# A change to a kernel

A Trainium2 kernel in raw Bass. Each change is traced through the code before it is run; then its result is given, and at the end why.

## The inputs

From the reference program:

~~~python
D_MODEL = 1024
BATCH = 1
SEQ = 1024
DEPTH = 1
DEC_BATCH = 8
DEC_SEQ = 8
PAST_LEN = 4096
PAGE_SIZE = 128
FOX_HEADS = 8
FOX_HEAD_DIM = 64
FOX_WIDTH = FOX_HEADS * FOX_HEAD_DIM
FOX_SCALE = FOX_HEAD_DIM ** -0.5
Q_BLOCK = 128
GLA_HEADS = 4
GLA_DK = D_MODEL // 2 // GLA_HEADS
GLA_DV = D_MODEL // GLA_HEADS
GLA_KW = GLA_HEADS * GLA_DK
GLA_VW = GLA_HEADS * GLA_DV
GLA_RANK = 16
GLA_TAU = 16.0
GLA_CHUNK = 64
EPS = 1e-6
SPLIT_SIZES = (FOX_WIDTH, FOX_WIDTH, FOX_WIDTH, FOX_HEADS, FOX_WIDTH,
               GLA_KW, GLA_KW, GLA_VW, GLA_RANK, GLA_VW,
               D_MODEL, D_MODEL)
SPLIT_POINTS = tuple(int(v) for v in np.cumsum(SPLIT_SIZES)[:-1])
D_IN = int(sum(SPLIT_SIZES))
kernel_name = "fox_gla_parallel_gated_decoder_step"
_drawn_inputs = setup_inputs
def setup_inputs(seed: int = 0) -> dict:
    key = jax.random.key(seed)
    ks = jax.random.split(key, 20)
    n_pages = PAST_LEN // PAGE_SIZE
    n_used = DEC_BATCH * n_pages
    n_phys = n_used + n_used // 4
    f32 = jnp.float32
    nrm = jax.random.normal
    x_prompt = nrm(ks[0], (BATCH, SEQ, D_MODEL), f32)
    x_sample = nrm(ks[1], (DEC_BATCH, DEC_SEQ, D_MODEL), f32)
    cache_k = nrm(ks[2], (DEPTH, n_phys, PAGE_SIZE, FOX_HEADS, FOX_HEAD_DIM), f32)
    cache_v = nrm(ks[3], (DEPTH, n_phys, PAGE_SIZE, FOX_HEADS, FOX_HEAD_DIM), f32)
    cache_logf = jax.nn.log_sigmoid(5.0 + 1.5 * nrm(ks[4], (DEPTH, n_phys, PAGE_SIZE, FOX_HEADS), f32))
    state_gla = 0.5 * nrm(ks[5], (DEPTH, DEC_BATCH, GLA_HEADS, GLA_DK, GLA_DV), f32)
    page_table = jax.random.permutation(ks[6], n_phys)[:n_used].reshape(DEC_BATCH, n_pages).astype(jnp.int32)
    ln_g = 1.0 + 0.05 * nrm(ks[7], (DEPTH, D_MODEL), f32)
    w_in = nrm(ks[8], (DEPTH, D_MODEL, D_IN), f32) * D_MODEL ** -0.5
    fox_b_f = 3.0 + 3.0 * jax.random.uniform(ks[9], (DEPTH, FOX_HEADS), f32)
    q_norm_g = 1.0 + 0.05 * nrm(ks[10], (DEPTH, FOX_HEAD_DIM), f32)
    k_norm_g = 1.0 + 0.05 * nrm(ks[11], (DEPTH, FOX_HEAD_DIM), f32)
    gla_w_a2 = nrm(ks[12], (DEPTH, GLA_RANK, GLA_KW), f32) * GLA_RANK ** -0.5
    gla_b_a = 0.1 * nrm(ks[13], (DEPTH, GLA_KW), f32)
    gla_norm_g = 1.0 + 0.05 * nrm(ks[14], (DEPTH, GLA_DV), f32)
    w_up_a = nrm(ks[15], (DEPTH, FOX_WIDTH, D_MODEL), f32) * FOX_WIDTH ** -0.5
    w_up_b = nrm(ks[16], (DEPTH, GLA_VW, D_MODEL), f32) * GLA_VW ** -0.5
    w_out = nrm(ks[17], (DEPTH, D_MODEL, D_MODEL), f32) * D_MODEL ** -0.5
    return {"x_prompt": x_prompt, "x_sample": x_sample, "cache_k": cache_k, "cache_v": cache_v,
            "cache_logf": cache_logf, "state_gla": state_gla, "page_table": page_table,
            "ln_g": ln_g, "w_in": w_in, "fox_b_f": fox_b_f, "q_norm_g": q_norm_g, "k_norm_g": k_norm_g,
            "gla_w_a2": gla_w_a2, "gla_b_a": gla_b_a, "gla_norm_g": gla_norm_g,
            "w_up_a": w_up_a, "w_up_b": w_up_b, "w_out": w_out}
def setup_inputs(seed=0):
    import zlib
    import numpy as np
    out = dict(_drawn_inputs(seed))
    spreads = {}
    factors = {'cache_logf': 6.767, 'q_norm_g': 8.0, 'gla_norm_g': 3.796}
    for name, (base, spread) in spreads.items():
        noise = np.random.default_rng([zlib.crc32(name.encode()), seed]).standard_normal(out[name].shape)
        drawn = base * np.exp(spread * noise) if base else spread * noise
        out[name] = __import__('jax').numpy.asarray(drawn.astype(out[name].dtype))
    for name, factor in factors.items():
        out[name] = (out[name] * factor).astype(out[name].dtype)
    return out
~~~

## The kernel

This version passes the check below. Parts that the changes do not touch are left out, as marked.

~~~python
from contextlib import ExitStack
import numpy as np
import concourse.bass as bass
from concourse import mybir
F32 = mybir.dt.float32
F32R = mybir.dt.float32r
I32 = mybir.dt.int32
ALU = mybir.AluOpType
ACT = mybir.ActivationFunctionType
AX_X = mybir.AxisListType.X
ds = bass.ds
P = 128
D = 1024
SEQ = 1024
# ... lines 15 to 21 left out
NHP = H // 2
GH, DK, DV = 4, 128, 256
# ... lines 24 to 35 left out
TT = SEQ // P
# ... lines 37 to 75 left out
def upto(i, per, k, base=0):
    return i * per + (base + max(k, 0) + 1)
# ... lines 78 to 80 left out
def sigmoid_act(act, wait, inc, z, g, split=False):
# ... lines 82 to 102 left out
        bank = [psum[:, n * 512:(n + 1) * 512] for n in range(8)]
# ... lines 104 to 137 left out
        before = nc.snapshot_sems()
# ... lines 139 to 145 left out
class WeightStream:
    def __init__(self, sem, dram, sources, raw, hi, lo, h_hi, h_lo, bank):
        self.dram, self.sources, self.raw, self.hi, self.lo = dram, sources, raw, hi, lo
        self.h_hi, self.h_lo, self.bank = h_hi, h_lo, bank
# ... lines 150 to 153 left out
        self.projected = sem("w_projected")
        self.z_read = sem("z_read")
    def phase(self, base, ring, joined=False, early=()):
        self.base, self.ring, self.joined = base, ring, joined
# ... lines 158 to 176 left out
    def load(self, sp, n):
        k = self.base + n + 2
# ... lines 179 to 183 left out
    def split_hi(self, act, n):
        k = self.base + n + 1
        act.wait_ge(self.loaded, 16 * k)
        act.wait_ge(self.projected, 1 + (self.at(n - 1, 2) + 1 if n else 3 * self.base))
        act.activation(self.hi[:, k % 2], self.raw[:], ACT.Copy).then_inc(self.hi_set, 1)
    def split_lo(self, dve, n):
        k = self.base + n + 1
# ... lines 191 to 193 left out
    def at(self, n, c):
        return self.early.get((n, c), 3 * (self.base + n) + c)
# ... lines 196 to 199 left out
    def project(self, pe, n, c, ks=range(KT_)):
        t0, w = CHUNKS[c]
        s = (self.base + n) % 2
        if ks[0] == 0:
            before = self.at(n, c) + 1 - len(self.ring)
            pe.wait_ge(self.lo_set, 1 + self.base + n + 1)
            pe.wait_ge(self.z_read, 1 + max(before, 0 if self.joined else 3 * self.base))
# ... lines 207 to 213 left out
V, K, Q, G = range(4)
FOX_PARTS = 4
FOX_LIFTED = ("vt", "kt", "nm", "pt", "pv", "lf", "ff", "lt")
def fox_tiles():
    return [(n, i) for i in range(NHP) for n in (V, K, Q, G)] + [("m", x) for x in range(GATES_IN_FOX)]
EARLY = [(n, c) for c in range(3) for n in range(2)]
def chunk_order():
    return EARLY + [(n, c) for n in range(2, len(fox_tiles())) for c in range(3)]
def projection_steps():
    out, after = [], {}
    tiles, order = fox_tiles(), chunk_order()
    at = {chunk: k for k, chunk in enumerate(order)}
    def later(k, part, *steps):
        after.setdefault((k, part), []).extend(steps)
    for c in range(3):
        later(at[1, c], FOX_PARTS - 1, (("ff", c), 4.2))
    for k, (n, c) in enumerate(order):
        kind, i = tiles[n]
        if kind in (K, Q):
            e = 3 * (kind - K) + c
            later(k, FOX_PARTS - 1, (("sq", n, c), 0))
            later(k + 1, 0, (("nm", i, e), 0.65))
            later(k + 1, 1, (("evac", n, c), 0))
        else:
            later(k + 1, 0, (("evac", n, c), 0))
        if kind in (G, "m"):
            later(k + 1, 1, (("ev_y", n, c), 0))
            later(k + 1, 2, (("ev_z", n, c), 0))
    for n, (kind, i) in enumerate(tiles):
        for p in range(3):
            if kind == V:
                later(at[n, 2] + 1, p + 1, (("vt", i, p), 0.45))
            if kind == K:
                later(at[n, 2] + 2, p + 1, (("kt", i, p), 0.45))
    q = at[Q, 0]
    for part, name in enumerate(("fa", "fe", "fl")):
        later(q, part + 1, ((name,), 0))
    later(q + 1, 1, (("lt",), 0.7))
    later(q + 1, 2, (("cbc", 0), 0))
    for k, (n, c) in enumerate(order):
        for part in range(FOX_PARTS):
            out.append((("z", n, c, part), 1.05))
            out += after.pop((k, part), [])
    for key in sorted(after):
        out += after[key]
    return out
def input_steps(proj):
    steps = [("xs", 0)]
    def tile(t):
        return ([("xs", t + 1)] if t < TT else []) + [("xt", t), ("xh", t)]
    for t in range(3):
        steps += tile(t)
    steps += [("ws", 0), ("ws", 1)]
    for c in range(2):
        k = next(k for k, (step, _) in enumerate(proj) if step == ("z", 0, c + 1, 0))
        group, proj = [step for step, _ in proj[:k]], proj[k:]
        for j in range(3):
            steps += tile(3 * c + 3 + j) + group[j * len(group) // 3:(j + 1) * len(group) // 3]
# ... lines 272 to 278 stand in the diff
        return [(("ex", i, t, hh), 0)]
    def turn(t, g, hh):
# ... lines 281 to 287 stand in the diff
        if t >= 4:
            out += turn(t, 1, 0) + exp(t + 1, 0) + turn(t, 1, 1)
        else:
            out += exp(t + 1, 0)
        out += largest(t + 1, 1) + [(("inv", i, t), 0)]
        if t:
            out += weigh(t - 1)
        out += exp(t + 1, 1)
    t = TT - 1
    out += turn(t, 0, 0) + turn(t, 0, 1) + turn(t, 1, 0) + turn(t, 1, 1) + [(("inv", i, t), 0)] + weigh(t - 1)
    return out + [(("cbc", i + 1), 0)] + weigh(t)
def fox_order():
    steps, proj = input_steps(projection_steps())
# ... lines 301 to 307 stand in the diff
        fill, proj = proj[:k], proj[k:]
        own = attention_steps(i)
        if i >= NHP - 2:
            g = i - (NHP - 2)
            own = own[:30] + [(("lfscan", g, h), 0) for h in range(H)] + own[30:36] + [(("lf", g), 0.2)] + own[36:]
        total, work = sum(c for _, c in fill), sum(c for _, c in own)
        done = placed = 0.0
        for s, cost in own:
            steps.append(s)
            done += cost * total / work
            while fill and placed + fill[0][1] <= done + 0.3:
                placed += fill[0][1]
                steps.append(fill.pop(0)[0])
        steps += [s for s, _ in fill]
        steps.append(("end", i))
    return steps
def build_fox(nc, ins, outs, scratch, gates, sem, sb, psum, bank, con, vec, cc, vv, epsb, gq8, stream, os_fm, q_s, k_s, newb, glr):
    with ExitStack() as ctx:
        v_fm = sb(ctx, "v_fm", [P, NT])
        k_fm = sb(ctx, "k_fm", [P, 2, NT])
        sq = sb(ctx, "sq", [P, 2, 384])
        inv = sb(ctx, "inv", [P, 2, 384])
        nmin = sb(ctx, "nmin", [P, 2, 2])
        den = sb(ctx, "den", [P, 2, 2])
        rden = sb(ctx, "rden", [P, 2, 2])
        suffix = sb(ctx, "suffix", [P, H])
        one = sb(ctx, "one", [P, 1])
        with ExitStack() as early:
            x_in = sb(early, "x_in", [P, TT + 1, D])
            hn = [sb(early, f"hn{s}", [P, D]) for s in range(2)]
            junk = sb(early, "x_junk", [P, D])
            w_second = sb(early, "w_second", [P, KT_, P])
            hg = [sb(early, f"hg{s}", [P, 4, P]) for s in range(2)]
            stat = sb(early, "x_stat", [P, 2, 4])
            w_gate = sb(early, "w_gate", [P, KT_, 48])
            w_gate_hi = sb(early, "w_gate_hi", [P, KT_, 48], F32R)
            w_gate_lo = sb(early, "w_gate_lo", [P, KT_, 48], F32R)
            ffx = sb(early, "ffx", [H, NT])
            ffa = sb(early, "ffa", [H, NT])
            logf = sb(early, "logf", [H, NT])
            cum = sb(early, "cum", [H, NT])
            ncum = sb(early, "ncum", [H, SEQ])
            lft = sb(early, "logf_tok", [P, TT + 1, H])
        v_tok = sb(ctx, "v_tok", [P, 2, TT + 1, P])
        k_tok = sb(ctx, "k_tok", [P, TT + 1, P])
        q_fm = sb(ctx, "q_fm", [P, 2, SEQ])
        cbc = sb(ctx, "cbc", [P, 2, SEQ])
        lfp = sb(ctx, "lfp", [P, 2, PAGE * H])
        prob = [sb(ctx, f"prob{s}", [P, 2, SEQ]) for s in range(2)]
        prob_t = [sb(ctx, f"prob_t{s}", [P, 2, TT, P]) for s in range(2)]
        ofox = sb(ctx, "ofox", [P, 2, SEQ])
        lfc = sb(ctx, "lfc", [P, H, PAGE])
        eg = sb(ctx, "eg", [P, 384])
# ... lines 361 to 370 left out
        logf_set, cum_set, lf_tok, a_stored = (sem(n) for n in ("logf_set", "cum_set", "lf_tok", "a_stored"))
        xp = ins["x_prompt"].rearrange("a l d -> (a l) d")
        xs = ins["x_sample"].rearrange("b l d -> (b l) d")
        def rows_of(t):
            return P if t < TT else NSAMP
        names = ("squared norm_ln norm_inv ks_kept g_abs g_exp g_ln g_y g_sig m_abs m_exp m_ln m_y m_sig s_mm s_masked s_read "
                 "exp_set pv_mm rden_set o_scaled o_gated").split()
        S = {n: sem("f_" + n) for n in names}
        lifted, lift_act, lift_dve = sem("f_lifted"), sem("f_lift_act"), sem("f_lift_dve")
        cbc_in, v_stored, k_stored, pg_in, later_in, m_out = (sem(n) for n in ("cbc_in", "v_stored", "k_stored", "pg_in", "later_in", "f_m_out"))
        lf_in = [sem(f"lf_in{g}") for g in range(2)]
        of_stored = [sem(f"of_stored{s}") for s in range(2)]
        one_set, page_cum, bias_set, fin_in, newb_set, b_stored = (sem(n) for n in
            ("one_set", "page_cum", "bias_set", "fin_in", "newb_set", "b_stored"))
        gq_set = sem("gq_set")
        SPLITS = {(n, 0 if n > 1 else 2, 1) for n in range(1, 4 * NHP + GATES_IN_FOX)}
        stream.phase(0, (0, 1), early=EARLY)
        steps = fox_order()
        tiles = fox_tiles()
        kp = outs["k_p"].rearrange("a b (t p) h d -> p (a b t) (h d)", p=P)
        vp = outs["v_p"].rearrange("a b (t p) h d -> p (a b t) (h d)", p=P)
        ks = outs["k_s"].rearrange("a b t h d -> (a b t) (h d)")
        vs = outs["v_s"].rearrange("a b t h d -> (a b t) (h d)")
        heads = [slice(hh * HD, (hh + 1) * HD) for hh in range(2)]
        def W(eng, name, i, per, k):
            eng.wait_ge(S[name], upto(i, per, k))
        def inc(m, name):
            m.then_inc(S[name], 1)
        def run(eng, handlers):
            for st in steps:
                if st[0] in handlers:
                    handlers[st[0]](*st[1:])
        def copier(st):
            if st[0] in ("pv", "lf", "ff", "lt"):
                return "dve"
            return ("dve", "act")[st[4]] if st[0] == "pt" else "act"
        lift_of, copies = {}, {"act": 0, "dve": 0}
        for st in steps:
            if st[0] in FOX_LIFTED:
                by = copier(st)
                copies[by] += 1
                lift_of[st] = (len(lift_of), by, copies[by])
        lift_at = list(lift_of)
        def lift_bank(*st):
            return bank[6 + lift_of[st][0] % 2]
        def wait_copied(eng, *st):
            n, by, count = lift_of[st]
            eng.wait_ge(lift_act if by == "act" else lift_dve, 1 + count)
        def wait_bank(eng, *st):
            n = lift_of[st][0]
            if n >= 2:
                wait_copied(eng, *lift_at[n - 2])
        def wait_lifted(eng, *st):
# ... lines 424 to 429 stand in the diff
            W(eng, "pv_mm", i, TT, t - 1)
            copy(prob_t[hh][:, t % 2, 4 * g:k1, :], lift_bank("pt", i, t, g, hh)[:, 0:(k1 - 4 * g) * P]
                 .rearrange("p (k q) -> p k q", q=P)).then_inc(sig, 1)
        with nc.Block() as block:
            @block.sync
            def _(sp):
                def x_load(t):
                    n = rows_of(t)
                    sp.dma_start(x_in[0:n, t, :], xp[t * P:(t + 1) * P, :] if n == P else xs).then_inc(x_loaded[t], 16)
                x_load(0)
                sp.dma_start(con[:], ins["const"][:, 0:NCONST]).then_inc(const_in, 16)
                sp.dma_start(vec[:], ins["vecs"]).then_inc(const_in, 16)
                x_load(1)
                x_load(2)
                stream.load_first(sp, w_second)
                sp.wait_ge(wg_zero, 1)
                sp.dma_start(w_gate[:, :, 0:H], ins["w_ff"]).then_inc(wg_in, 16)
                sp.dma_start(w_gate[:, :, 32:32 + RANK], ins["w_lr"]).then_inc(wg_in, 16)
                for t in range(3, TT + 1):
                    x_load(t)
                def logf_out():
                    sp.wait_ge(lf_tok, 2)
                    sp.dma_start(outs["logf_p"].rearrange("(t p) h -> p t h", p=P), lft[:, 0:TT, :]).then_inc(a_stored, 16)
                    sp.dma_start(outs["logf_s"], lft[0:NSAMP, TT, :]).then_inc(a_stored, 16)
                def cum_out():
                    sp.wait_ge(cum_set, 3)
                    sp.dma_start(scratch["ncum"], ncum[:]).then_inc(a_stored, 16)
                    sp.dma_start(scratch["cum_s"], cum[:, SEQ:NT]).then_inc(a_stored, 16)
                def new_bias():
                    for h in range(H):
                        for half in range(2):
                            r0 = head_row(h, half)
                            sp.dma_start(newb[r0:r0 + TS, :], scratch["cum_s"][h:h + 1, :].to_broadcast([TS, NSAMP]))\
                              .then_inc(fin_in, 16)
                def bias_rows(i):
                    if i == NHP:
                        return
                    if i == 0:
                        sp.wait_ge(a_stored, 4 * 16)
                    W(sp, "s_read", i, 2 * TT, 0)
                    for hh in range(2):
                        sp.dma_start(cbc[:, hh, :], scratch["ncum"][2 * i + hh:2 * i + hh + 1, :].to_broadcast([P, SEQ])).then_inc(cbc_in, 16)
                def z(n, c, part):
                    if c == 1 and part == 1:
                        stream.load(sp, n)
                def v_store(i, p):
                    if p == 2:
                        wait_copied(sp, "vt", i, 2)
                        sp.dma_start(vp[:, :, i * P:(i + 1) * P], v_tok[:, i % 2, 0:TT, :]).then_inc(v_stored, 16)
                        sp.dma_start(vs[:, i * P:(i + 1) * P], v_tok[0:NSAMP, i % 2, TT, :]).then_inc(v_stored, 16)
# ... lines 480 to 530 left out
            def _(act):
# ... lines 532 to 562 left out
                def copy_out(tok, b, p):
                    if p < 2:
                        return copied(tok[:, 4 * p:4 * p + 4, :], b.rearrange("p (t c) -> p t c", t=4))
                    return copied(tok[0:NSAMP, TT, :], b[0:NSAMP, 0:P])
                def v_out(i, p):
                    wait_lifted(act, "vt", i, p)
                    if i == 0 and p == 0:
                        act.wait_ge(x_turned, 1 + 2 * (TT + 1))
                    if p == 0 and i >= 2:
                        act.wait_ge(v_stored, 32 * i)
                        W(act, "pv_mm", i - 1, TT, 0)
                    copy_out(v_tok[:, i % 2], lift_bank("vt", i, p), p).then_inc(lift_act, 1)
                def k_out(i, p):
                    wait_lifted(act, "kt", i, p)
                    if p == 0 and i:
                        act.wait_ge(k_stored, 32 * i)
                    copy_out(k_tok, lift_bank("kt", i, p), p).then_inc(lift_act, 1)
                    if p == 2:
                        wait_z(act, i, K, 2)
                        inc(copied(k_s[:, i:i + 1, :], k_fm[:, i % 2, SEQ:NT].unsqueeze(1)), "ks_kept")
                def z(n, c, part):
                    if (n, c, part) in SPLITS:
                        stream.split_hi(act, n)
                def square(n, c):
                    kind, i = tiles[n]
                    e = 3 * (kind - K) + c
                    w = CHUNKS[c][1]
                    act.wait_ge(stream.projected, stream.chunk(n, c))
                    if e >= 2:
                        wait_lifted(act, "nm", i, e - 2)
                    elif i:
                        wait_lifted(act, "nm", i - 1, e + 4)
                    inc(act.activation(sq[:, e % 2, 0:w], stream.bank_of(n, c), ACT.Square), "squared")
                def norm(i, e):
                    w = CHUNKS[e % 3][1]
                    wait_lifted(act, "nm", i, e)
                    if 6 * i + e >= 2:
                        x, y = divmod(6 * i + e - 2, 6)
                        wait_z(act, x, K + y // 3, y % 3)
                    act.activation(inv[:, e % 2, 0:w], lift_bank("nm", i, e)[:, 0:w], ACT.Ln, bias=epsb[:], scale=1.0 / HD)\
                       .then_inc(lift_act, 1)
                    wait_copied(act, "nm", i, e)
                    inc(act.activation(inv[:, e % 2, 0:w], inv[:, e % 2, 0:w], ACT.Exp, scale=-0.5), "norm_inv")
                def evac(n, c):
                    kind, i = tiles[n]
                    w = CHUNKS[c][1]
                    zb = stream.bank_of(n, c)
                    if kind == G:
                        act.wait_ge(stream.projected, stream.chunk(n, c))
                        if c:
                            wait_z(act, i, G, c - 1)
                        elif i:
                            wait_z(act, i - 1, G, 2)
                        sigmoid_act(act, lambda name: W(act, name, i, 3, c + 1), inc, zb, eg[:, 0:w], split=True)
                    if kind == "m":
                        act.wait_ge(stream.projected, stream.chunk(n, c))
                        if 3 * i + c:
                            act.wait_ge(m_out, 16 * (3 * i + c))
                        sigmoid_act(act, lambda name: W(act, "m" + name[1:], i, 3, c + 1), lambda m, name: inc(m, "m" + name[1:]),
                                    zb, tm[:, 0:w], split=True)
                def ev_y(n, c):
                    kind, i = tiles[n]
                    w = CHUNKS[c][1]
                    if kind == "m":
                        sigmoid_act_end(act, lambda name: W(act, "m" + name[1:], i, 3, c + 1), lambda m, name: inc(m, "m" + name[1:]), tm[:, 0:w])
                    else:
                        sigmoid_act_end(act, lambda name: W(act, name, i, 3, c + 1), inc, eg[:, 0:w])
                def exp(i, t, hh):
                    W(act, "s_read", i, 2 * TT, 2 * t + hh + 1)
                    W(act, "rden_set", i, TT, t - 1)
                    p = prob[hh][:, t % 2, 0:(t + 1) * P]
                    inc(act.activation(p, p, ACT.Exp, bias=nmin[:, t % 2, hh:hh + 1], scale=-1.0,
                                       accum_out=den[:, t % 2, hh:hh + 1]), "exp_set")
                def turned(i, t, g, hh):
                    if hh == 1:
                        copy_pt(act, copied, lift_act, i, t, g, hh)
                run(act, {"xs": stats, "xh": high, "ws": split_first, "fe": ff_exps, "vt": v_out, "kt": k_out, "z": z, "sq": square, "nm": norm, "evac": evac, "ev_y": ev_y, "ex": exp, "pt": turned})
            @block.vector
            def _(dve):
                opened(dve, lift_dve, x_scaled, x_gained, *(S[n] for n in ("g_y", "m_y", "s_masked", "s_read", "rden_set", "o_scaled", "o_gated")))
                T = dve.tensor_tensor
                stream.open_dve(dve)
                dve.wait_ge(const_in, 32)
                dve.tensor_scalar(gq8[:], vv("gq"), HD ** -0.5, None, ALU.mult).then_inc(gq_set, 1)
                def scale(t):
                    n, s = rows_of(t), t % 2
                    dve.wait_ge(rms_inv, 1 + t + 1)
                    dve.wait_ge(x_turned, 1 + max(2 * (t - 1), 0))
                    dve.tensor_scalar(hn[s][0:n, :], x_in[0:n, t, :], stat[0:n, s, 2:3], None, ALU.mult).then_inc(x_scaled, 1)
                def gain(t):
                    n, s = rows_of(t), t % 2
                    for g in range(2):
                        dve.wait_ge(x_turned, 1 + 2 * t + g + 1)
                        if t:
                            dve.wait_ge(h_lo_set, 2 * (t - 1) + g + 1)
                        by = vv("ln_g", P, 4 * g, 4).unsqueeze(2).to_broadcast([P, 4, n])
                        T(hg[g][:, :, 0:n], bank[2 + 2 * s + g].rearrange("p (k t) -> p k t", k=4)[:, :, 0:n], by, ALU.mult).then_inc(x_gained, 1)
                def split_first(g):
                    stream.split_lo_first(dve, g, w_second)
                    if g:
                        dve.wait_ge(wg_hi, 1)
                        T(w_gate_lo[:], w_gate[:], w_gate_hi[:].bitcast(F32), ALU.subtract).then_inc(wg_lo, 1)
                def ff_out(c):
                    t0, w = CHUNKS[c]
                    b = lift_bank("ff", c)
                    wait_lifted(dve, "ff", c)
# ... lines 669 to 695 left out
                def evac(n, c):
                    kind, i = tiles[n]
                    t0, w = CHUNKS[c]
                    wp = min(w, SEQ - t0)
                    zb = stream.bank_of(n, c)
                    if kind == V:
                        dve.wait_ge(stream.projected, stream.chunk(n, c))
                        if i and c == 0:
                            wait_lifted(dve, "vt", i - 1, 2)
                        dve.tensor_copy(v_fm[:, t0:t0 + w], zb).then_inc(stream.z_read, 1)
                    if kind in (K, Q):
                        e = 3 * (kind - K) + c
                        r = inv[:, e % 2, 0:w]
                        W(dve, "norm_inv", i, 6, e + 1)
                        if i >= 2 and c == 0:
                            W(dve, "s_mm", i - 1, TT, 0)
                    if kind == K:
                        if c == 0 and i:
                            W(dve, "ks_kept", i, 1, 0)
                        dve.scalar_tensor_tensor(out=k_fm[:, i % 2, t0:t0 + w], in0=zb, scalar=vv("gk"), in1=r, op0=ALU.mult,
                                                 op1=ALU.mult).then_inc(stream.z_read, 1)
                    if kind == Q:
                        if i == 0 and c == 0:
                            dve.wait_ge(gq_set, 1)
                            dve.wait_ge(x_turned, 1 + 2 * (TT + 1))
                        if c == 2:
                            dve.scalar_tensor_tensor(out=q_s[:, i:i + 1, :], in0=zb[:, LASTP:].unsqueeze(1), scalar=gq8[:],
                                                     in1=r[:, LASTP:].unsqueeze(1), op0=ALU.mult, op1=ALU.mult)
                        dve.scalar_tensor_tensor(out=q_fm[:, i % 2, t0:t0 + wp], in0=zb[:, 0:wp], scalar=gq8[:], in1=r[:, 0:wp],
                                                 op0=ALU.mult, op1=ALU.mult).then_inc(stream.z_read, 1)
                def ev_y(n, c):
                    kind, i = tiles[n]
                    w = CHUNKS[c][1]
                    zb = stream.bank_of(n, c)
                    if kind == "m":
                        sigmoid_dve(dve, lambda name: W(dve, "m" + name[1:], i, 3, c + 1), lambda m, name: inc(m, "m" + name[1:]), zb, tm[:, 0:w])
                        W(dve, "m_y", i, 3, c + 1)
                        dve.sem_inc(stream.z_read, 1)
                    else:
                        sigmoid_dve(dve, lambda name: W(dve, name, i, 3, c + 1), inc, zb, eg[:, 0:w])
                def ev_z(n, c):
                    kind, i = tiles[n]
                    t0, w = CHUNKS[c]
                    wp = min(w, SEQ - t0)
                    zb = stream.bank_of(n, c)
                    if kind == G:
                        sig = eg[:, 0:w]
                        W(dve, "g_sig", i, 3, c + 1)
                        if i == 0 and c == 0:
                            dve.wait_ge(a_stored, 4 * 16)
                        if i >= 2:
                            dve.wait_ge(of_stored[i % 2], 16 * (i // 2))
                        if c == 2:
# ... lines 749 to 755 stand in the diff
                    inc(T(diag, diag, cc("causal"), ALU.add), "s_masked")
                    W(dve, "s_masked", i, 2 * TT, 2 * t + hh + 1)
                    if t == 0:
                        dve.wait_ge(cbc_in, i * 32 + 32)
                    stream.pass_waits(dve)
                    inc(dve.tensor_tensor_reduce(out=prob[hh][:, t % 2, 0:n], in0=psum[:, base:base + n], in1=cbc[:, hh, 0:n], scale=-1.0,
                                                 scalar=BIG, op0=ALU.add, op1=ALU.min, accum_out=nmin[:, t % 2, hh:hh + 1]), "s_read")
                def turned(i, t, g, hh):
                    if hh == 0:
                        copy_pt(dve, dve.tensor_copy, lift_dve, i, t, g, hh)
                def invert(i, t):
                    W(dve, "exp_set", i, 2 * TT, 2 * t + 2)
                    if t >= 2:
                        wait_lifted(dve, "pv", i, t - 2)
                    elif i:
                        wait_lifted(dve, "pv", i - 1, TT + t - 2)
                    inc(dve.reciprocal(rden[:, t % 2, :], den[:, t % 2, :]), "rden_set")
                def gate(i, t):
                    o = ofox[:, i % 2, t * P:(t + 1) * P]
                    b = lift_bank("pv", i, t)
                    wait_lifted(dve, "pv", i, t)
                    wait_z(dve, i, G, ((t + 1) * P - 1) // CHUNKS[0][1])
                    inc(T(o, b[:, P:2 * P], o, ALU.mult), "o_scaled")
                    W(dve, "o_scaled", i, TT, t + 1)
                    T(o, b[:, 0:P], o, ALU.mult).then_inc(lift_dve, 1)
                    wait_copied(dve, "pv", i, t)
                    dve.sem_inc(S["o_gated"], 1)
                def lf_scan(g, h):
                    if h == 0:
                        dve.wait_ge(one_set, 1)
                        dve.wait_ge(lf_in[g], 16 * P)
                        if g:
                            dve.wait_ge(b_stored, 4 * 16)
                    dve.tensor_tensor_scan(lfc[:, h, :], one[:].to_broadcast([P, PAGE]),
                                           lfp[:, g, :].rearrange("p (t h) -> p h t", h=H)[:, h, :], 0.0, ALU.mult, ALU.add).then_inc(page_cum, 1)
                def lf_bias(g):
                    wait_lifted(dve, "lf", g)
                    dve.tensor_copy(suffix[:], lift_bank("lf", g)[:, 0:H]).then_inc(lift_dve, 1)
                    wait_copied(dve, "lf", g)
                    T(lfc[:], suffix[:].unsqueeze(2).to_broadcast([P, H, PAGE]), lfc[:], ALU.subtract).then_inc(bias_set, 1)
                run(dve, {"xs": scale, "xt": gain, "ws": split_first, "ff": ff_out, "fa": ff_abs, "fl": ff_sums, "lt": logf_tokens, "z": z, "evac": evac, "ev_y": ev_y, "ev_z": ev_z, "sm": smax, "pt": turned, "inv": invert, "pv": gate, "lfscan": lf_scan, "lf": lf_bias})
                dve.wait_ge(fin_in, 16 * 2 * H)
                nb = newb[:].rearrange("r (b k) -> r b k", b=NB)
                T(nb, cc("newmask").unsqueeze(1).to_broadcast([P, NB, TS]), nb, ALU.subtract).then_inc(newb_set, 1)
            @block.tensor
            def _(pe):
                opened(pe, lifted, x_turned, S["s_mm"], S["pv_mm"])
                stream.open_pe(pe)
                pe.wait_ge(const_in, 32)
                def turn_x(t):
                    n, s = rows_of(t), t % 2
                    pe.wait_ge(x_scaled, 1 + t + 1)
                    for g in range(2):
                        pe.wait_ge(x_gained, 1 + max(2 * (t - 2) + g + 1, 0))
                        for k in range(4):
                            kk = 4 * g + k
                            m = pe.transpose(bank[2 + 2 * s + g][:, k * P:k * P + n], hn[s][0:n, kk * P:(kk + 1) * P], cc("ident", n)[:, 0:n])
                        m.then_inc(x_turned, 1)
                def forget(c):
                    t0, w = CHUNKS[c]
                    pe.wait_ge(wg_lo, 1)
                    wait_bank(pe, "ff", c)
                    b = lift_bank("ff", c)
                    for k in range(KT_):
                        for a, (wt, h) in enumerate(((w_gate_hi, stream.h_hi), (w_gate_hi, stream.h_lo), (w_gate_lo, stream.h_hi))):
                            m = pe.matmul(b[0:48, 0:w], wt[:, k, :], h[:, k, t0:t0 + w], start=(k == 0 and a == 0), stop=(k == KT_ - 1 and a == 2))
                    m.then_inc(lifted, 1)
                def turn_logf():
                    pe.wait_ge(logf_set, 1)
                    wait_bank(pe, "lt")
                    stream.pass_waits(pe)
                    for t in range(TT + 1):
                        m = pe.transpose(lift_bank("lt")[0:rows_of(t), t * H:(t + 1) * H], logf[:, t * P:t * P + rows_of(t)], cc("ident", H)[:, 0:H])
                    m.then_inc(lifted, 1)
                def z(n, c, part):
                    if n < 2 and part == 0:
                        pe.wait_ge(h_lo_set, 2 * (3 * c + 3))
                    stream.project(pe, n, c, range(part * KT_ // FOX_PARTS, (part + 1) * KT_ // FOX_PARTS))
                def turn(st, src, p):
                    wait_bank(pe, *st)
                    stream.pass_waits(pe)
                    for t in (range(4 * p, 4 * p + 4) if p < 2 else [TT]):
                        n = P if t < TT else NSAMP
                        m = pe.transpose(lift_bank(*st)[0:n, (t % 4) * P:(t % 4) * P + P], src[:, t * P:t * P + n], cc("ident"))
                    m.then_inc(lifted, 1)
                def v_turn(i, p):
                    wait_z(pe, i, V, 2)
                    turn(("vt", i, p), v_fm, p)
                def k_turn(i, p):
                    wait_z(pe, i, K, 2)
                    turn(("kt", i, p), k_fm[:, i % 2], p)
                def norm_sum(i, e):
                    w = CHUNKS[e % 3][1]
                    W(pe, "squared", i, 6, e + 1)
                    wait_bank(pe, "nm", i, e)
                    stream.pass_waits(pe)
                    pe.matmul(lift_bank("nm", i, e)[:, 0:w], cc("bdones"), sq[:, e % 2, 0:w], start=True, stop=True).then_inc(lifted, 1)
# ... lines 853 to 864 stand in the diff
                    W(pe, "exp_set", i, 2 * TT, 2 * t + hh + 1)
                    wait_bank(pe, "pt", i, t, g, hh)
                    stream.pass_waits(pe)
                    out = lift_bank("pt", i, t, g, hh)
                    for k in range(4 * g, min(4 * g + 4, t + 1)):
                        m = pe.transpose(out[:, (k - 4 * g) * P:(k - 4 * g + 1) * P], prob[hh][:, t % 2, k * P:(k + 1) * P], cc("ident"))
                    m.then_inc(lifted, 1)
                def weigh(i, t):
                    if t % 4 == 0:
                        wait_copied(pe, "vt", i, t // 4)
                    for hh in range(2):
                        wait_copied(pe, "pt", i, t, t // 4, hh)
                    wait_bank(pe, "pv", i, t)
                    stream.pass_waits(pe)
                    b = lift_bank("pv", i, t)
                    for k in range(t + 1):
                        for hh, head in enumerate(heads):
                            m = pe.matmul(b[head, 0:P], v_tok[:, i % 2, k, head], prob_t[hh][:, t % 2, k, :], start=(k == 0), stop=(k == t))
                    inc(m, "pv_mm")
                    W(pe, "rden_set", i, TT, t + 1)
                    stream.pass_waits(pe)
                    for hh, head in enumerate(heads):
                        m = pe.matmul(b[head, P:2 * P], rden[:, t % 2, hh:hh + 1].to_broadcast([P, HD]), cc("ident"), start=True, stop=True)
                    m.then_inc(lifted, 1)
                def page_suffix(g):
                    pe.wait_ge(page_cum, H * (g + 1))
                    pe.wait_ge(later_in, 16)
                    wait_bank(pe, "lf", g)
                    stream.pass_waits(pe)
                    pe.matmul(lift_bank("lf", g)[:, 0:H], later[:], lfc[:, :, PAGE - 1:PAGE].rearrange("p h o -> p (h o)"),
                              start=True, stop=True).then_inc(lifted, 1)
                run(pe, {"xt": turn_x, "ff": forget, "lt": turn_logf, "z": z, "vt": v_turn, "kt": k_turn, "nm": norm_sum, "sc": scores, "pt": turn_prob, "pv": weigh, "lf": page_suffix})
PARTS = 4
SP = HALF // 512
V0, V1, GQ, GK, G0, G1 = range(6)
STAGES = NB + 2
LEAD = 12.0
LIFTED = ("kt", "pt", "pn", "od")
def decode_steps():
    out = []
    for s in range(STAGES):
        a, b = s - 1, s - 2
        has_k, has_a, has_b = s < NB, 0 <= a < NB, 0 <= b < NB
        for m in range(NPG // 4):
            if has_k:
                out += [(("kt", s, 4 * m + j), 0.45) for j in range(4)]
            if m == 0:
                if has_b:
                    out.append((("pt", b, NPG // 4 - 1), 0.25))
                if has_a:
                    out += [(("sc", a, NPG // 4 - 1), 1.0), (("new", a), 0.2), (("soft", a), 0), (("exp", a), 0), (("vn_load", a), 0)]
                if has_k and s >= 1:
                    out.append((("qbd", s), 0))
            else:
                if has_k:
                    out.append((("sc", s, m - 1), 1.0))
# ... lines 921 to 924 left out
            if m <= 1 and has_b:
                out.append((("pv", b, NPG // 4 - 2 + m), 1.1))
            if m >= 2 and has_a:
                out.append((("pv", a, m - 2), 1.1))
# ... lines 929 to 943 left out
def gla_steps():
# ... lines 945 to 964 left out
    for i in range(GH):
# ... lines 966 to 973 left out
        head, after_k = run_of([(n, i) for n in (V0, V1, GQ, GK)], last)
        body, last = run_of([tile for tile in tiles[at[G0, i]:at[V0, i + 1] if i + 1 < GH else len(tiles)]], after_k)
        cut = next(k for k, (step, _) in enumerate(body) if step == ("z", at[G0, i], 1, 0))
        out.append((("start", i), 0))
        for step in head + body[:cut]:
# ... lines 979 to 984 left out
        body = body[cut:]
        cut = next(k for k, (step, _) in enumerate(body) if step[0] == "z" and step[1] == at[G0, i] + 2)
        out += mix([x for t in range(3) for x in chain[t]], body[:cut])
        body = body[cut:]
        if i < GH - 1:
            out += mix([x for t in range(3, TT) for x in chain[t]] + sample, body)
        else:
            cut = next(k for k, (step, _) in enumerate(body) if step == ("ev_z", at[G1, i], 2))
            out += mix([x for t in range(3, TT) for x in chain[t]] + sample, body[:cut])
            out += mix(body[cut:], [(("sstate", i, r), 0.55) for r in range(NHB)])
# ... lines 995 to 1018 left out
def build_gla(block, ins, outs, scratch, gates, sem, sb, psum, bank, cc, vv, epsb, stream, os_fm, q_s, k_s, newb, glr):
    GTS = TT + 1
    NK, NV, SLOTS = 5, 4, 5
    with ExitStack() as ctx:
# ... lines 1023 to 1047 left out
        sc = sb(ctx, "sc", [P, SLOTS, 512])
# ... lines 1049 to 1061 left out
        for names, n in (("dc_mm dc_abs dc_exp dc_ln dc_min dc_y dc_cum", 3), ("v_turned vt_set", 6), ("kd_turned kd_set", 3),
# ... lines 1063 to 1067 left out
                         ("mx1 mx2 mx3 dn0 dn1 dn2 dn3", 1), ("exp2", SP + 1), ("pv", NPG), ("pvn u_set", 1)):
            for n_ in names.split():
                per[n_] = n
        S = {n: sem("c_" + n) for n in per}
# ... lines 1072 to 1090 left out
        def W(eng, name, i, k):
            eng.wait_ge(S[name], upto(i, per[name], k))
# ... lines 1093 to 1128 left out
        def lift_p(eng, copy, sig, s, g):
            wait_lifted(eng, "pt", s, g)
            W(eng, "pv", 0, 4 * (s * V_SETS + g - 1))
# ... lines 1132 to 1134 left out
        def _(sp):
# ... lines 1136 to 1150 left out
            def vstep(s, g):
                for x in range(4):
                    a = s * NPG + 4 * g + x + NV
                    if a < NB * NPG:
                        W(sp, "pv", s, 4 * g + x + 1)
# ... lines 1156 to 1163 left out
            run(sp, {"kt": kstep, "pv": vstep, "z": z})
# ... lines 1165 to 1169 left out
        def _(pool):
# ... lines 1171 to 1173 left out
            def prep(j):
# ... lines 1175 to 1179 left out
                for half in range(2):
                    for h in range(H):
                        r0 = head_row(h, half)
                        src = scratch["bias"][s * H + h:s * H + h + 1, half * HALF + c * 512:half * HALF + (c + 1) * 512]
                        pool.dma_start(sc[r0:r0 + TS, j % SLOTS, :], src.to_broadcast([TS, 512])).then_inc(sc_in[j % SLOTS], 16)
# ... lines 1185 to 1214 left out
        def _(act):
# ... lines 1216 to 1234 left out
            def exp(s):
                W(act, "mx3", s, 1)
                W(act, "dn0", s, 0)
                for c in range(SP + 1):
                    piece = sc[:, (s * SP + c) % SLOTS, :] if c < SP else sc_new[:, s % 2, 0:TS]
# ... lines 1240 to 1244 left out
            def out(s):
                W(act, "pv", s, NPG)
# ... lines 1247 to 1334 left out
        def _(dve):
# ... lines 1336 to 1352 left out
            def sstep(s, n):
                if n % 2:
                    c = n // 2
                    dst = sc[:, (s * SP + c) % SLOTS, :]
# ... lines 1357 to 1536 left out
            run(dve, {"sum": total, "kt": kstep, "pt": pstep, "sc": sstep, "soft": soft, "od": od, "start": start,
# ... lines 1538 to 1541 left out
        def _(pe):
            opened(pe, lifted, *(S[n] for n in ("dc_mm v_turned kd_turned att_mm o_mm u_mm ot_mm su_mm sc_mm new_mm pv pvn").split()))
# ... lines 1544 to 1571 left out
            def pstep(s, g):
# ... lines 1573 to 1575 left out
                for h in range(2):
                    m = pe.transpose(lift_bank("pt", s, g)[:, h * P:(h + 1) * P], sc[:, (s * SP + g // 2) % SLOTS, (2 * (g % 2) + h) * P:(2 * (g % 2) + h + 1) * P],
                                     cc("ident"))
                m.then_inc(lifted, 1)
            def vstep(s, g):
# ... lines 1581 to 1583 left out
                for h in range(4):
# ... lines 1585 to 1593 left out
                    inc(m, "pv")
# ... lines 1595 to 1700 left out
            run(pe, {"kt": kstep, "sc": sstep, "new": new, "pt": pstep, "pv": vstep, "pn": pn, "pnv": pnv, "od": od, "decay": decay,
# ... lines 1702 to 1722 left out
def build_merge(block, ins, outs, scratch, gates, sem, sb, bank, con, cc, stream, os_fm, masks_read, gla_done):
# ... lines 1724 to 1726 left out
    with ExitStack() as ctx:
# ... lines 1728 to 1740 left out
        S = {n: sem("d_" + n) for n in per}
# ... lines 1742 to 1748 left out
        base = 4 * NHP + 6 * GH + first
        stream.phase(base, (0, 1), joined=True)
# ... lines 1751 to 1755 left out
        def W(eng, name, i, k):
            eng.wait_ge(S[name], upto(i, per[name], k))
        def inc(m, name):
            m.then_inc(S[name], 1)
        def wo(j):
            if j < 2:
                return stream.hi[:, (base + OUT + j) % 2], stream.lo[:, (base + OUT + j) % 2]
# ... lines 1763 to 1849 left out
        def _(act):
# ... lines 1851 to 1874 left out
            for j in range(1, KT_):
                k = base + OUT + j
# ... lines 1877 to 1879 left out
        def _(dve):
# ... lines 1881 to 1910 left out
            for j in range(1, KT_):
                k = base + OUT + j
# ... lines 1913 to 1927 left out
        def _(pe):
# ... lines 1929 to 1936 left out
            for j in range(KT_):
                s = (UP + j) % 2
                pe.wait_ge(up_in[j % 2], 16 * (j // 2 + 1))
                for c, (t0, w) in enumerate(CHUNKS):
# ... lines 1941 to 1945 left out
                    if c == 0:
                        pe.wait_ge(stream.lo_set, 1 + base + UP + j + 1)
# ... lines 1948 to 1962 left out
            for half in range(2):
                for j in range(4 * half, 4 * half + 4):
                    pe.wait_ge(stream.lo_set, 1 + base + OUT + j + 1)
# ... lines 1966 to 2055 left out
~~~

## The check

Each version is built for the chip and then run in the instruction-level simulator with its race detector on. The run must end, and the outputs must be finite and agree with the reference within bounds. A version can fail by a data race, a semaphore race, a deadlock, NaN or inf, wrong values, a read of memory that it has not written, or a refusal by the build. The simulator fills memory that was never written with NaN and refuses most reads of bytes that still belong to an earlier tile.

## Change 1, to the kernel above

~~~diff
--- before.py
+++ after.py
@@ -272,7 +272,7 @@
     return steps, proj
 def attention_steps(i):
     def scores(t):
-        return [(("sc", i, t), 0.28 * (t + 1) + 0.1)]
+        return [(("sc", i, t), 0.28 * (t + 1) + 0.8)]
     def largest(t, hh):
         return [(("sm", i, t, hh), 0)]
     def exp(t, hh):
@@ -281,7 +281,7 @@
         n = min(4, t + 1 - 4 * g)
         return [(("pt", i, t, g, hh), 0.11 * n + 0.05)]
     def weigh(t):
-        return [(("pv", i, t), 0.22 * (t + 1) + 0.3)]
+        return [(("pv", i, t), 0.22 * (t + 1) + 1.0)]
     out = scores(0) + largest(0, 0) + exp(0, 0) + largest(0, 1) + exp(0, 1)
     for t in range(TT - 1):
         out += scores(t + 1) + turn(t, 0, 0) + largest(t + 1, 0) + turn(t, 0, 1)
@@ -301,7 +301,7 @@
     def cut(step):
         return next((k for k, (s, _) in enumerate(proj) if s == step), len(proj))
     for i in range(NHP):
-        k = cut(("z", 4 * i + G, 1, 0))
+        k = cut(("z", 4 * i + G, 1, 1))
         steps += [s for s, _ in proj[:k]]
         proj = proj[k:]
         k = cut(("z", 4 * (i + 1) + G, 0, 0)) if i < NHP - 1 else len(proj)
@@ -424,6 +424,8 @@
             eng.wait_ge(lifted, 1 + lift_of[st][0] + 1)
         def wait_z(eng, i, kind, c):
             eng.wait_ge(stream.z_read, stream.chunk(4 * i + kind, c))
+        def score_bank(t, hh):
+            return 2 + 2 * hh + (t % 2 if t < 4 else 0)
         def copy_pt(eng, copy, sig, i, t, g, hh):
             k1 = min(4 * g + 4, t + 1)
             wait_lifted(eng, "pt", i, t, g, hh)
@@ -749,7 +751,7 @@
                             T(os_fm[:, i:i + 1, :], zb[:, LASTP:].unsqueeze(1), sig[:, LASTP:].unsqueeze(1), ALU.mult)
                         T(ofox[:, i % 2, t0:t0 + wp], zb[:, 0:wp], sig[:, 0:wp], ALU.mult).then_inc(stream.z_read, 1)
                 def smax(i, t, hh):
-                    base = (2 + 2 * hh) * 512
+                    base = score_bank(t, hh) * 512
                     n = (t + 1) * P
                     W(dve, "s_mm", i, TT, t + 1)
                     diag = psum[:, base + t * P:base + n]
@@ -853,12 +855,12 @@
                 def scores(i, t):
                     if t == 0:
                         wait_z(pe, i, Q, 2)
-                    W(pe, "s_read", i, 2 * TT, 2 * t)
+                    W(pe, "s_read", i, 2 * TT, 2 * t - 2 if t < 4 else 2 * t)
                     stream.pass_waits(pe)
                     for c in range(0, t + 1, 4):
                         n = min(4, t + 1 - c) * P
                         for hh, head in enumerate(heads):
-                            m = pe.matmul(bank[2 + 2 * hh + c // 4][:, 0:n], q_fm[head, i % 2, t * P:(t + 1) * P],
+                            m = pe.matmul(bank[score_bank(t, hh) + c // 4][:, 0:n], q_fm[head, i % 2, t * P:(t + 1) * P],
                                           k_fm[head, i % 2, c * P:c * P + n], start=True, stop=True)
                     inc(m, "s_mm")
                 def turn_prob(i, t, g, hh):
~~~

### Trace

1. Hunks in order.
 - `scores`: cost constant 0.1 to 0.8. This affects only step placement in `fox_order`.
 - `weigh`: cost constant 0.3 to 1.0, same effect.
 - `fox_order`: the unconditional prefix for each i now ends before `("z", 4*i+G, 1, 1)`, so z part 0 of gate chunk 1 and what follows it precede attention i.
 - `score_bank(t, hh)`: new helper over PSUM banks 2 to 5.
 - `smax`: base taken from `score_bank`.
 - `scores` wait: `s_read` count 2t-2 for t<4, else 2t.
 - `scores` output: `bank[score_bank(t, hh) + c // 4]`.

2. Bank map. hh=0: t=0,2 gives bank 2; t=1,3 gives bank 3; t=4..7 gives base 2, with c=0 in bank 2 and c=4 in bank 3. hh=1: 4, 5, 4, 5, then 4 and 5. For t<4, `range(0, t + 1, 4)` has only c=0, and n is at most 512 fp32, one bank. No output reaches 6 or 7 (lift) or 0, 1 (stream ring). The DVE base is the same function times 512. At t=3, hh=1 the base is 2560, the diagonal is 2944:3072 and the read is 2560:3072, exactly bank 5. Writer and reader agree.

3. Does the weaker wait protect the reused bank? `upto` gives i*16 + max(k,0) + 1, where the extra 1 is the opening increment, and each `smax` adds one `s_read` per hh.
 - i=0: t=0 has k=-2, value 1; t=1 has k=0, value 1, into fresh banks 3 and 5.
 - t=2: k=2, value 3, so both `smax` of t=0 are finished before banks 2 and 4 are rewritten.
 - t=3: k=4, value 5, so those of t=1 are finished.
 - t=4: k=8, value 9, so t=0..3 are all read before the four banks are written.
 - t=7: k=14, value 15.
 - i=1: t=0 and t=1 both need 17, all sixteen reads of i=0, including t=7 in all four banks.
 No premature reuse exists. While DVE reads bank 2, PE may write 3, which the Trainium skill's PSUM page allows: a collision needs the same bank and quadrant. The line that closes this is `W(pe, "s_read", i, 2 * TT, 2 * t - 2 if t < 4 else 2 * t)`.

4. Banks 3 and 5 are now first used by attention at t=1 of i=0. Could `gain` still be reading them? Input tile 7 uses banks 4, 5 and tile 8 uses 2, 3. PE has already passed `wait_z(pe, i, Q, 2)` at t=0. That `z_read` increment comes from the DVE evacuation of Q, which lies after every `gain` in DVE order; the skill calls VectorE a strict FIFO, and the increment fires on completion. `x_turned` is also awaited at Q's evacuation. The input readers are finished.

5. Can both heads' matmuls hit one bank from different row tiles? Heads use partitions 0-63 and 64-127, two row tiles, so a shared bank would collide. hh=0 writes 2 or 3, hh=1 writes 4 or 5. With t=1 issued beside t=0: t=0 uses 2/4 and t=1 uses 3/5. All disjoint. At t=2 against t=1 likewise; at t=4 the `s_read` wait implies earlier `s_mm` completion. Each score matmul has `start=True, stop=True`, so there is no open accumulation to clear.

6. `prob`, `nmin` and `den` have two slots by t%2. Was their reuse held by the old 2t wait? `smax(t)` writes `prob[hh][:, t % 2]` after `W(dve, "s_mm", i, TT, t + 1)`. In the list, the turns of t-2 precede `scores(t)`: iteration t-1 starts with `scores(t)` and iteration t-2 holds those turns. PE MATMULs complete in order, so `s_mm` count t+1 implies the transposes of t-2 read the slot. Those transposes waited for `exp_set` of t-2, so ACT had also read `nmin`. `den` is held by `W(act, "rden_set", i, TT, t - 1)`. At an i boundary, all turns of i-1 precede `scores(i,0)`. This chain never used the removed part.

7. Operands k_fm and q_fm: DVE rewrites slot i%2 only after `W(dve, "s_mm", i - 1, TT, 0)` for i>=2, which covers all of i-2. `cbc` is reloaded after `W(sp, "s_read", i, 2 * TT, 0)`, all reads of the previous pair. Neither count changes.

8. Placement risk: `gate` does `wait_z(dve, i, G, ((t + 1) * P - 1) // CHUNKS[0][1])`, and the increment is made by DVE's own `ev_z`. If `ev_z(G,0)` landed after `pv(0)`, DVE would block forever. `CHUNKS[0][1]` is 384 (LASTP and the 384-wide buffers fit this), so pv 0..2 need chunk 0, 3..5 chunk 1, 6..7 chunk 2.
 Own work now: scores 0.28*36+6.4 = 16.48; pv 0.22*36+8 = 15.92; turns 2*(3.96+0.6) = 9.12; total 41.52. Fill for i<3: 7 gate parts + 36 parts = 43*1.05 = 45.15, nm 5*0.65 = 3.25, vt and kt 2.7; total 51.1. Ratio 1.23.
 After `sc(0)`: done 1.33, limit 1.63, z(G,1,1) and `ev_y(G,0)` placed. After `sc(1)`: own 2.44, done 3.00, limit 3.30, z(G,1,2), `ev_z(G,0)` and z(G,1,3) placed. `pv(0)` comes in iteration t=1, later.
 `ev_z(G,1)` follows the 6th fill z, 6.3, at own about 4.9; before pv(3) own is about 18.9. `ev_z(G,2)` follows the 10th z, 10.5, at own about 8.3, long before pv(6).

9. The i=3 fill depends on `GATES_IN_FOX`, whose value is left out. With one merge tile: (7+12)*1.05 = 19.95, ratio 0.48. Own before pv(0) is 1.08+1.36+0.32+1.64+0.54 = 4.94, done 2.37, limit 2.67; the second z ends at 2.10, so `ev_z(G,0)` is in. Before pv(3): 18.9*0.48 = 9.1, above 6.0. Before pv(6): own about 36.2, done 17.4, above 10.2. More tiles raise the ratio. Only zero tiles would endanger it, and the code's "m" handlers suggest at least one.

10. Moved prefix: after z(G,1,0) comes `evac(G,0)`, now before attention. Its ACT part waits for `projected` of (G,0), already issued, and for `wait_z(act, i - 1, G, 2)`, whose `ev_z` sits in fill i-1. PE's z(G,1,0) awaits the ring slot of Q chunk 2, whose `evac` came at (G,0) part 1. Projection order itself is unchanged, so loads, splits and `eg` reuse follow as before.

11. Lift banks: `lift_of` is rebuilt from the same `steps` list all engines run, so bank parity and copy counts follow the new order. `wait_bank` for entry n awaits the copy of n-2, at an earlier step. For `pt` the second wait is `pv_mm` count t-1, meaning pv(t-2), placed in iteration t-1. `inv(t)` awaits pv(t-2) too, and `weigh(t)` awaits `inv(t)`, listed before it. Each of these waits points backwards or into its own step, so they form no cycle.

12. Weighing. The riskiest new access is PE writing banks 3/5 at t=1 and 2/4 at t=2 while DVE may be behind; the 2t-2 wait, with the full 2t at t=4, closes it. The remaining doubt is the unseen `GATES_IN_FOX` and other left-out handlers. The forecast is a pass.

Verdict before the run: it passes the check (chance of passing: 93 in 100).

### Result

The version failed with a data race.

~~~text
RaceCondition: Single-core race (core 0)
WRITE(eg) without proper synchronization with prior op READ(logf_tok) that updates a_stored to 64, but this WRITE only waited on a_stored >= 0. The prior op is SDMA packets on HWDGE queue of SP (qSPDynamicHW) engines 0,1,2,3,4,5,6,7,8,9,10,11,12,13,14,15 (#23 on engine 0).
Prior Instruction I-82 :  SP DMACopy out=[dt.float32@out_logf_s_set:[[8, 64], [1, 8]]] in=[dt.float32@logf_tok_set+64:[[72, 64], [1, 8]]] queue=qSPDynamicHW mode=Copy oob_is_err=True cce_op=AluOpType.bypass single_packet=False ant_dge_precooked=False  update:S[a_stored]+=16
Current Instruction I-4030 : ACT Activation wait:S[w_projected]>=11 out=[dt.float32@eg_set:[[384, 128], [1, 384]]] in=[dt.float32@psum_set+512:[[4096, 128], [1, 384]], 0, 1, 0] func=ActivationFunctionType.Abs  update:S[f_g_abs]++1
~~~

## Trying a fix

The message sets the ACT `Abs` that writes `eg` against SP's DMA of `logf_tok` to `logf_s`. That DMA takes `a_stored` to 64, while ACT is known to have waited only for 0. `eg` likely takes bytes released by the `early` stack. ACT's cover was indirect: SP's `bias_rows(0)` waits for 64, `smax` waits for `cbc_in`, and `exp` waits for `s_read`. Before the change `evac(G,0)` followed `exp(0,0,0)`. The new `cut` line puts it ahead of attention. Undoing that line alone would not help: with the new costs the limit after `sc(0)` is about 1.6, above 1.05, so it would still precede `exp`. A repair can give ACT its own wait for all four stores before the first `eg` write. DVE's wait in `ev_z` comes too late for that.

~~~diff
--- before.py
+++ after.py
@@ -616,4 +616,6 @@
                         elif i:
                             wait_z(act, i - 1, G, 2)
+                        else:
+                            act.wait_ge(a_stored, 4 * 16)
                         sigmoid_act(act, lambda name: W(act, name, i, 3, c + 1), inc, zb, eg[:, 0:w], split=True)
                     if kind == "m":
~~~

The new branch runs once, at pair 0 and chunk 0, before the `Abs`. The full count 64 covers both `lft` stores and both cumulative-sum stores. A cycle is unlikely: SP already waits for the same count at `cbc` 0, a step before the gate tile, and the stores depend on earlier forget-gate work. DVE writes `eg` likely only behind ACT's signals. The remaining risk is another released tile, or an order in left-out handlers, that this race hid. Chance of passing: 88 in 100.

The patched version passed the check.

The run confirms that the patched version ends, passes the race detector and agrees with the reference; it was not run on a chip. The patch cures the fault and keeps the whole change. It gives up only the overlap of the first gate chunk's `Abs`, and of the ACT work queued behind it, with the four stores. That SP runs `bias_rows` at the `cbc` step rests on a left-out handler table, a guess the forecast does not mark. That DVE touches `eg` only behind ACT's signals rests on the body of `sigmoid_dve`, which is left out too.

## Why change 1 failed

A write to reused SBUF must be ordered after the DMA still reading it; the simulator's message reports that rule broken. In the passing kernel only list order protected ACT: `sc(0)` gave 0.38 * 52.15/30.32 + 0.3 = 0.95, below the 1.05 of `z(G,1,0)`, so `evac` came after both first exps. A chip has the same hazard: the Trainium skill's DMA page makes the completion semaphore the ordering.

The trace in hindsight. Step 10 went wrong. It saw that `evac(G,0)` is "now before attention", listed its waits as `projected` and the previous pair's `z_read`, and concluded that "`eg` reuse follow as before". It treated `eg` only as its own previous contents and never asked what lay at those bytes before i=0, or what ACT had waited for by then. The printed code pointed there: the `early` block closes before `eg` is allocated, and DVE's `ev_z` has `if i == 0 and c == 0:` with `dve.wait_ge(a_stored, 4 * 16)` before its write to `ofox`, while ACT's `evac` had no such line before the patched version.

Step 1 called the cost changes placement only, and step 8 used them only against deadlock. With the old cut, the new costs alone would give 1.08 * 52.15/41.52 + 0.3 = 1.66, enough to place `z(G,1,0)` and its `evac` before `sm` and `exp` (not run). Step 12 ranked the PSUM banks as the riskiest access; the message names no fault there.

To carry over. When a change to a step list moves an engine's first write into a buffer that reuses a closed allocation, find which earlier step on that engine carried the wait for the old readers, DMAs included, and check that it still comes first or that the write has a wait of its own.
